# A change to a kernel

A Trainium2 kernel in Tile. Each change is traced through the code before it is run; then its result is given, and at the end why.

## The inputs

From the reference program:

~~~python
D_MODEL = 1024
BATCH = 1
SEQ = 256
DEPTH = 1
MOBA_HEAD_DIM = 64
MOBA_HEADS = (D_MODEL // 2) // MOBA_HEAD_DIM
MOBA_WIDTH = MOBA_HEADS * MOBA_HEAD_DIM
MOBA_BLOCK = 256
MOBA_TOPK = 3
Q_BLOCK = 128
GLA_HEADS = 4
GLA_VAL_DIM = (D_MODEL // 2) // GLA_HEADS
GLA_KEY_DIM = GLA_VAL_DIM // 2
GLA_VWIDTH = GLA_HEADS * GLA_VAL_DIM
GLA_KWIDTH = GLA_HEADS * GLA_KEY_DIM
GLA_GATE_RANK = 16
GLA_GATE_TAU = 16.0
GLA_CHUNK = 64
MIX_WIDTH = MOBA_WIDTH + GLA_VWIDTH
IN_COLS = 3 * MOBA_WIDTH + 2 * GLA_KWIDTH + 2 * GLA_VWIDTH + GLA_GATE_RANK
D_FF = 256 * ((8 * D_MODEL // 3 + 255) // 256)
CONV_WIDTH = 3
ROPE_THETA = 10000.0
EPS = 1e-6
kernel_name = "hymba_moba_gla_convglu"
_drawn_inputs = setup_inputs
def setup_inputs(seed: int = 0) -> dict:
    key = jax.random.key(seed)
    ks = jax.random.split(key, 16)
    f32 = jnp.float32
    D, L = D_MODEL, DEPTH
    nrm = lambda k, shape, fan: jax.random.normal(k, shape, f32) * (fan ** -0.5)
    return {
        "x": jax.random.normal(ks[0], (BATCH, SEQ, D), f32),
        "attn_norm_g": 1.0 + 0.02 * jax.random.normal(ks[1], (L, D), f32),
        "w_in": nrm(ks[2], (L, D, IN_COLS), D),
        "w_gate_up": nrm(ks[3], (L, GLA_GATE_RANK, GLA_KWIDTH), GLA_GATE_RANK),
        "b_gate": 0.1 * jax.random.normal(ks[4], (L, GLA_KWIDTH), f32),
        "gla_norm_g": 1.0 + 0.02 * jax.random.normal(ks[5], (L, GLA_HEADS, GLA_VAL_DIM), f32),
        "w_out": nrm(ks[6], (L, MIX_WIDTH, D), MIX_WIDTH),
        "ffn_norm_g": 1.0 + 0.02 * jax.random.normal(ks[7], (L, D), f32),
        "w_ffn_up": nrm(ks[8], (L, D, 2 * D_FF), D),
        "conv_w": nrm(ks[9], (L, CONV_WIDTH, 2 * D_FF), CONV_WIDTH),
        "conv_b": 0.02 * jax.random.normal(ks[10], (L, 2 * D_FF), f32),
        "w_ffn_down": nrm(ks[11], (L, D_FF, D), D_FF),
        "final_norm_g": 1.0 + 0.02 * jax.random.normal(ks[12], (D,), f32),
    }
def setup_inputs(seed=0):
    import zlib
    import numpy as np
    out = dict(_drawn_inputs(seed))
    spreads = {}
    factors = {'attn_norm_g': 2.83,
     'b_gate': 3.184,
     'gla_norm_g': 6.462,
     'ffn_norm_g': 4.105,
     'conv_b': 4.192,
     'final_norm_g': 2.892}
    for name, (base, spread) in spreads.items():
        noise = np.random.default_rng([zlib.crc32(name.encode()), seed]).standard_normal(out[name].shape)
        drawn = base * np.exp(spread * noise) if base else spread * noise
        out[name] = __import__('jax').numpy.asarray(drawn.astype(out[name].dtype))
    for name, factor in factors.items():
        out[name] = (out[name] * factor).astype(out[name].dtype)
    return out
~~~

## The kernel

This version passes the check below. Parts that the changes do not touch are left out, as marked.

~~~python
from contextlib import ExitStack
import numpy as np
import concourse.bass as bass
import concourse.tile as tile
from concourse import mybir
from concourse._compat import with_exitstack
F32 = mybir.dt.float32
F32R = mybir.dt.float32r
I32 = mybir.dt.int32
AF = mybir.ActivationFunctionType
ALU = mybir.AluOpType
D = 1024
S = 256
KT = 8
HM, HD = 8, 64
HG, DK, DV = 4, 64, 128
RANK = 16
WARM = 7
TAU = 16.0
DFF = 2816
NP = DFF // 128
EPS = 1e-6
NG = 256 + RANK + 256
LEVELS = [32, 16, 8, 4, 2, 1, 64]
P_FG, P_BG, P_CW, P_CB = 0, 8, 10, 10 + 3 * 2 * NP
NPAR = P_CB + 2 * NP
@with_exitstack
def trunk_kernel(ctx: ExitStack, tc: tile.TileContext, xT_d, wG_d, w5_d, wo_d, up_d, dn_d,
                 par_d, gla_g_d, fin_g_d, wgu_d, cos_d, sin_d, causal_d, lvl_d, ident_d, out_d):
    nc = tc.nc
    V, A, T, DMA = nc.vector, nc.scalar, nc.tensor, nc.sync
    ctx.enter_context(tc.manual_schedule(engines={mybir.EngineType.PE}))
    const = ctx.enter_context(tc.tile_pool(name="const", bufs=1))
    ring = ctx.enter_context(tc.tile_pool(name="ring", bufs=1))
    main = ctx.enter_context(tc.tile_pool(name="main", bufs=1))
    ps_acc = ctx.enter_context(tc.tile_pool(name="ps_acc", bufs=4, space=bass.MemoryType.PSUM))
    ps_att = ctx.enter_context(tc.tile_pool(name="ps_att", bufs=4, space=bass.MemoryType.PSUM))
    def acc():
        return ps_acc.tile([128, 512], F32, name="acc")
    def att():
        return ps_att.tile([128, 512], F32, name="att")
    par = const.tile([128, NPAR], F32, name="par")
    cos = const.tile([128, S], F32, name="cos")
    sin = const.tile([128, S], F32, name="sin")
    causal = const.tile([128, 256], F32, name="causal")
    lvl = const.tile([128, len(LEVELS), 32], F32, name="lvl")
    ident = const.tile([128, 128], F32, name="ident")
    id64 = const.tile([128, 64], F32, name="id64")
    wgu = const.tile([RANK, 256], F32, name="wgu")
    ones = const.tile([128, 128], F32, name="ones")
    eps = const.tile([128, 1], F32, name="eps")
    nc.gpsimd.memset(ones, 1.0)
    nc.gpsimd.memset(eps, EPS)
    warm = const.tile([128, 128], F32, name="warm")
    V.memset(warm, 0.0)
    wp = att()
    def warming(n, w):
        for _ in range(n):
            T.matmul(wp[:, :w], warm, warm[:, :w], start=True, stop=True)
# ... lines 60 to 66 stand in the diff
            for a in range(0, self.n, self.piece):
                DMA.dma_start(self.raw[:, a:a + self.piece], self.src[:, a:a + self.piece])
# ... lines 69 to 78 stand in the diff
            self.split_hi(a, b)
            self.split_lo(a, b)
        def view(self, w):
            k = self.n // w
            return (self.hi[:, :self.n].rearrange("p (k w) -> p k w", k=k),
                    self.lo[:, :self.n].rearrange("p (k w) -> p k w", k=k))
    def mm3(out, sh, sl, mh, ml, first, last, **kw):
        T.matmul(out, sh, mh, start=first, stop=False, **kw)
        T.matmul(out, sh, ml, start=False, stop=False, **kw)
        T.matmul(out, sl, mh, start=False, stop=last, **kw)
    slots = []
    first_use = []
    for s in range(4):
        slots.append(Slot(wG_d[:, 2 * s:2 * s + 2, :].rearrange("p k w -> p (k w)"), 2 * NG))
# ... lines 93 to 99 stand in the diff
            slots.append(Slot(wo_d[kh, jg], 2048))
            first_use.append(48 + 8 * kh + 4 * jg)
    ups = []
    for i in range(NP):
        ups.append(Slot(up_d[i], 2048))
    items = slots + ups
    nload = [0]
    def load_next():
        if nload[0] < len(items):
            items[nload[0]].load()
            nload[0] += 1
    xg = main.tile([128, KT + KT * S], F32, name="xg")
    pag = xg[:, :KT]
    xT = xg[:, KT:].rearrange("p (k t) -> p k t", k=KT)
    ah = main.tile([128, KT, S], F32R, name="ah", tag="ah")
    al = main.tile([128, KT, S], F32R, name="al", tag="al")
    xsqs = main.tile([128, KT, S], F32, name="xsqs", tag="mh")
    ml = main.tile([128, KT, S], F32R, name="ml")
    rsx = main.tile([128, 8], F32, name="rsx")
    slots[0].raw = ring.tile([128, 2048], F32, name="raw", bufs=RAW)
    def load_x(q, k0, k1):
        a, b = (KT + S * k0 if k0 else 0), KT + S * k1
        q.dma_start(xg[:, a:b], xT_d[:, a:b])
    with tc.manual_schedule(engines={mybir.EngineType.Activation}):
        load_x(A, 0, 1)
        load_x(A, 1, 2)
        A.preload_act_table_set("natural_log_exp_and_others")
    for a, b in ((0, 272), (272, NG), (NG, 2 * NG)):
        DMA.dma_start(slots[0].raw[:, a:b], slots[0].src[:, a:b])
    nload[0] = 1
    load_x(DMA, 2, 4)
    load_next()
    load_x(DMA, 4, 6)
# ... lines 133 to 138 stand in the diff
                               op0=ALU.mult, op1=ALU.subtract)
    def rsqrt_t(r, ss, n, tmp):
        v, t = tmp
        V.tensor_scalar(v, ss, 1.0 / n, EPS, op0=ALU.mult, op1=ALU.add)
        A.activation(t, ss, AF.Ln, scale=1.0 / n, bias=eps)
        A.activation(r, t, AF.Exp, scale=-0.5)
        V.tensor_mul(t, r, r)
        V.scalar_tensor_tensor(t, t, -0.5, v, op0=ALU.mult, op1=ALU.mult)
        V.scalar_tensor_tensor(r, t, 1.5, r, op0=ALU.add, op1=ALU.mult)
    def rsqrt(r, ss, n, tmp):
        v, t = tmp
        V.tensor_scalar(v, ss, 1.0 / n, EPS, op0=ALU.mult, op1=ALU.add)
        V.tensor_scalar(t.bitcast(I32), v.bitcast(I32), 1, None, op0=ALU.logical_shift_right)
        yield
        V.tensor_scalar(r.bitcast(I32), t.bitcast(I32), -1.0, float(0x5F3759DF),
                        op0=ALU.mult, op1=ALU.add)
        for _ in range(3):
            V.tensor_mul(t, r, r)
            yield
            V.scalar_tensor_tensor(t, t, -0.5, v, op0=ALU.mult, op1=ALU.mult)
            V.scalar_tensor_tensor(r, t, 1.5, r, op0=ALU.add, op1=ALU.mult)
# ... lines 160 to 166 stand in the diff
    AT = at.tile([128, 8, 128], F32, name="ATf")
# ... lines 168 to 185 stand in the diff
    glag = at.tile([128, 512], F32, name="glag")
    sm = at.tile([128, 64], F32, name="sm")
    def rstd(tt):
        return rsx[:, tt:tt + 1]
    st = {}
    def xsq(n):
        A.activation(xsqs[:, 2 * n:2 * n + 2], xT[:, 2 * n:2 * n + 2], AF.Square)
    def xadd(n):
        V.tensor_add(xsqs[:, 0:2], xsqs[:, 0:2], xsqs[:, 2 * n:2 * n + 2])
    def xsum():
        s1 = at.tile([128, S], F32, name="s1")
        V.tensor_add(s1, xsqs[:, 0], xsqs[:, 1])
        st["s1"] = s1
        st["mh"] = main.tile([128, KT, S], F32R, name="mh", tag="mh")
    def xnorm():
        p = att()
        for tt in range(2):
            T.matmul(p[:, tt:tt + 1], st["s1"][:, tt * 128:(tt + 1) * 128], ones[:, 0:1],
                     start=True, stop=True)
        rsqrt_t(rsx[:, 0:2], p[:, 0:2], D, (rsx[:, 4:6], rsx[:, 6:8]))
    def xrow():
        p = att()
# ... lines 208 to 215 stand in the diff
        A.activation(gqk[:, tt, 272:528], b[:, :256], AF.Copy, scale=rstd(tt))
    def g_transpose_lr():
        p = att()
        for tt in range(2):
            T.transpose(p[:RANK, tt * 128:(tt + 1) * 128], gqk[:, tt, 256:272], ident)
# ... lines 221 to 232 stand in the diff
                               op0=ALU.mult, op1=ALU.mult)
        V.tensor_add(id64, ident[:, 0:64], ident[:, 64:128])
        dg = at.tile([128, 2, 2, 2], F32, name="dg")
# ... lines 236 to 243 stand in the diff
            T.matmul(p[:, pr * S:(pr + 1) * S], wgu[:, pr * 128:(pr + 1) * 128], lrT,
                     start=True, stop=True)
        st["z"] = p
    def g_gate():
        z = st["z"]
        e = at.tile([128, 512], F32, name="e", bufs=2)
        mn = at.tile([128, 512], F32, name="d", bufs=2)
        for pr in range(2):
            b = par[:, P_BG + pr:P_BG + pr + 1]
            A.activation(e[:, pr * S:(pr + 1) * S], z[:, pr * S:(pr + 1) * S], AF.Abs, bias=b)
            V.tensor_scalar(mn[:, pr * S:(pr + 1) * S], z[:, pr * S:(pr + 1) * S], b, 0.0,
                            op0=ALU.add, op1=ALU.min)
        A.activation(e, e, AF.Exp, scale=-1.0)
        A.activation(e, e, AF.Ln, bias=1.0)
        st["mn"], st["ln"] = mn, e
    def g_scan():
        la = at.tile([128, 512], F32, name="d", bufs=2)
        V.tensor_sub(la, st["mn"], st["ln"])
        V.tensor_tensor_scan(Gc, resets, la, 0.0, op0=ALU.mult, op1=ALU.add)
    lv = {}
    def lvl_a(l):
# ... lines 265 to 278 stand in the diff
        e = lv[l]
        kt, qt = kts[l % 2], qts[l % 2]
# ... lines 281 to 307 stand in the diff
        p = st["lv", l]
        if b == 64:
            A.activation(AT[0:64, :, 64:128], p[0:64].rearrange("p (i t) -> p i t", i=8), AF.Copy)
            return
        n = 32 // b
        o = ATd.rearrange("p i (n two b) -> p i n two b", two=2, b=b)[:, :, :, 1, :]
        m = lvl[:, l].bitcast(I32).rearrange("p (n b) -> p n b", b=b)[:, None].to_broadcast([128, 8, n, b])
        V.copy_predicated(o, m, p[:, :256].rearrange("p (i n b) -> p i n b", i=8, b=b))
    def lvl_join():
        A.activation(AT[64:128, :, 64:128], ATd[64:128], AF.Copy)
        A.activation(AT[0:64, :, 0:64], ATd[0:64], AF.Copy)
    def l128_a():
        d = at.tile([128, 2, 128], F32, name="d", bufs=2)
        e = at.tile([128, 2, 2, 128], F32, name="e", bufs=2)
        G4 = Gc.rearrange("p (a b t) -> p a b t", a=2, b=2)
        V.tensor_sub(d, G4[:, :, 0, 127:128].to_broadcast([128, 2, 128]), G4[:, :, 0, :])
        A.activation(e[:, 0], d, AF.Exp, scale=1.0 / TAU)
        A.activation(e[:, 1], G4[:, :, 1, :], AF.Exp, scale=1.0 / TAU)
        lv["128"] = e
    def l128_b():
# ... lines 328 to 336 stand in the diff
            T.matmul(p[:, pr * 256:(pr + 1) * 256], kts[1][:, pr * 128:(pr + 1) * 128],
                     qt128[:, pr].rearrange("p h t -> p (h t)"), start=True, stop=True)
        A.activation(AT01.rearrange("p a t -> p (a t)"), p, AF.Copy)
    def gv_evac(tt):
        A.activation(gv[:, tt], st["gv"][tt], AF.Copy, scale=rstd(tt))
    def gr_evac(tt):
        A.activation(gr[:, tt], st["r"][tt], AF.Silu, scale=rstd(tt))
    def g_av(tt):
        p = att()
        for h in range(HG):
            pr, hh = divmod(h, 2)
            o = p[:, h * DV:(h + 1) * DV]
            vs = slice(h * DV, (h + 1) * DV)
            if tt == 1:
                T.matmul(o, AT01[:, pr * 2 + hh], gv[:, 0, vs], start=True, stop=False)
            i = (pr * 2 + tt) * 2 + hh
            T.matmul(o, AT[:, i], gv[:, tt, vs], start=(tt == 0), stop=True)
        st["o", tt] = p
    def g_norm(tt):
        p = st["o", tt]
        c = 16 * tt
        jk = at.tile([128, 512], F32, name="e", bufs=2)
        for h in range(HG):
            A.activation(jk[:, h * DV:(h + 1) * DV], p[:, h * DV:(h + 1) * DV], AF.Square,
                         accum_out=sm[:, c + h:c + h + 1])
        rsqrt_t(sm[:, c + 4:c + 8], sm[:, c:c + 4], DV, (sm[:, c + 8:c + 12], sm[:, c + 12:c + 16]))
        y = at.tile([128, 512], F32, name="y", bufs=2)
        for h in range(HG):
            hs = slice(h * DV, (h + 1) * DV)
            V.scalar_tensor_tensor(y[:, hs], p[:, hs], sm[:, c + 4 + h:c + 5 + h], glag[:, hs],
# ... lines 367 to 377 stand in the diff
        V.tensor_mul(y, y, gr[:, tt])
        for h in range(HG):
            T.transpose(p[:, h * 128:(h + 1) * 128], y[:, h * 128:(h + 1) * 128], ident)
        pv = p.rearrange("p (h t) -> p h t", h=4)
        ts = slice(tt * 128, (tt + 1) * 128)
# ... lines 383 to 438 stand in the diff
            h = 2 * pr + hh
            pt = st["pt", h]
            o = p[64 * hh:64 * hh + 64, :S]
            vs = slice(64 * h, 64 * h + 64)
            T.matmul(o, mv[:, 0, vs], pt[:, 0:256], start=True, stop=False)
            T.matmul(p[64 * hh:64 * hh + 64, 128:256], mv[:, 1, vs], pt[:, 256:384],
                     start=False, stop=True)
        mh = st["mh"]
        A.activation(mh[:, pr], p[:, :S], AF.Copy)
        V.tensor_sub(ml[:, pr], p[:, :S], mh[:, pr])
# ... lines 449 to 510 stand in the diff
            sl.alloc()
        xsplit(k)
        if k == 1:
            xsq(0)
        sl.split(a, a + NG)
    slots[0].alloc()
    V.tensor_copy(slots[0].hi[:, :272], slots[0].raw[:, :272])
    xsplit(0)
    slots[0].split_hi(272, NG)
    slots[0].split_lo(0, 272)
    slots[0].split_lo(272, NG)
    for k in range(1, 5):
# ... lines 523 to 542 stand in the diff
    names = ["G", "q", "k", "v", "gv", "r"]
    for q in range(48):
        g, k = divmod(q, 8)
        emit(q)
        if k == 0:
            if g == 0:
                st["G"] = [(acc(), att()) for _ in range(2)]
            else:
                st[names[g]] = [acc() for _ in range(2)]
        if g == 0:
            h_, l_ = slots[k // 2].view(NG)
            kk = k % 2
        else:
# ... lines 556 to 565 stand in the diff
                for c, (c0, c1) in enumerate(((0, 272), (272, 528))):
                    for tt in range(2):
                        T.matmul(st["G"][tt][c][:, :c1 - c0], sta[:, k, tt * 128:(tt + 1) * 128],
# ... lines 569 to 575 stand in the diff
            sl = al[:, k, tt * 128:(tt + 1) * 128]
            mm3(st[names[g]][tt], sh, sl, h_[:, kk], l_[:, kk], k == 0, k == KT - 1)
    hh_ = main.tile([128, KT, S], F32R, name="hh", tag="ah")
    hl_ = main.tile([128, KT, S], F32R, name="hl", tag="al")
    wacc = [acc() for _ in range(4)]
    sq = {}
    for q in range(48, 64):
        ph, j = divmod(q - 48, 8)
        emit(q)
        if q == 56:
            ctx.enter_context(tc.manual_schedule())
        o = wacc[j % 4][:, (j // 4) * S:(j // 4 + 1) * S]
        h_, l_ = slots[14 + 2 * ph + j // 4].view(512)
        cs = slice((j % 4) * 128, (j % 4 + 1) * 128)
        for kk in range(4):
            k = 4 * ph + kk
            mm3(o, h_[:, kk, cs], l_[:, kk, cs], st["mh"][:, k], ml[:, k],
                ph == 0 and kk == 0 and j < 4, ph == 1 and kk == 3, skip_group_check=True)
        if ph == 1:
            if j == 0:
                ap_.close()
                ff = ctx.enter_context(tc.tile_pool(name="ffn", bufs=1, reuse_waits="tile"))
                sqs = ff.tile([128, KT, S], F32, name="sqs", tag="big")
            if j % 4 == 0:
                ups[j // 4].alloc()
            hT = xT
            piece = (j % 4 * 512, j % 4 * 512 + 512) if j < 6 else None
            if piece:
                ups[j // 4].split_hi(*piece)
            V.tensor_add(hT[:, j], o, xT[:, j])
            A.activation(hh_[:, j], hT[:, j], AF.Copy, scale=par[:, P_FG + j:P_FG + j + 1])
            if piece:
                ups[j // 4].split_lo(*piece)
            V.scalar_tensor_tensor(hl_[:, j], hT[:, j], par[:, P_FG + j:P_FG + j + 1], hh_[:, j],
                                   op0=ALU.mult, op1=ALU.subtract)
            A.activation(sqs[:, j], hT[:, j], AF.Square)
    downs = {}
    def dload(i):
        d = ff.tile([128, D], F32, name="draw", bufs=3)
        DMA.dma_start(d, dn_d[i])
        downs[i] = [d]
    def dhi(i):
        hi = ff.tile([128, D], F32R, name="dhi", bufs=4)
        lo = ff.tile([128, D], F32R, name="dlo", bufs=4)
        A.activation(hi, downs[i][0], AF.Copy)
        downs[i] += [hi, lo]
    def dlo(i):
        d, hi, lo = downs[i]
        V.tensor_sub(lo, d, hi)
# ... lines 625 to 629 left out
    def ffn_stat_a():
        p = acc()
        for tt in range(2):
            T.matmul(p[:, tt:tt + 1], s1[:, tt * 128:(tt + 1) * 128], ones[:, 0:1], start=True, stop=True)
        rs = ff.tile([128, 8], F32, name="rs")
        st["rs"] = rs
        return rsqrt(rs[:, 0:2], p[:, 0:2], D, (rs[:, 2:4], rs[:, 4:6]))
    def ffn_stat_c():
        rs = st["rs"]
        p2 = acc()
        for tt in range(2):
            T.matmul(p2[:, tt * 128:(tt + 1) * 128], rs[:, tt:tt + 1].to_broadcast([128, 128]), ident,
                     start=True, stop=True)
        A.activation(rb, p2[:, :S], AF.Copy)
    upo, cv, gg = {}, {}, {}
    SPLIT_BANKS = (0, NP - 1)
    def up_alloc(i):
        if i in SPLIT_BANKS:
            upo[i] = [att()[:, :S], att()[:, :S]]
        else:
            p = att()
            upo[i] = [p[:, :S], p[:, S:], p]
    def up_mm(i, half, ks):
        h_, l_ = ups[i].view(256)
        cs = slice(half * 128, half * 128 + 128)
        for k in ks:
            mm3(upo[i][half], h_[:, k, cs], l_[:, k, cs], hh_[:, k], hl_[:, k], k == 0, k == KT - 1)
    def conv_u(i, a):
        u = us[i % 3]
        if a is None:
            V.tensor_tensor(u[:, :, 2:], upo[i][2].rearrange("p (a t) -> p a t", a=2),
                            rb[:, None, :].to_broadcast([128, 2, S]), op=ALU.mult)
        else:
            V.tensor_mul(u[:, a, 2:], upo[i][a], rb)
    def conv_a(i, a):
        u = us[i % 3]
        if i not in cv:
            cv[i] = ff.tile([128, 2, S], F32, name="c", bufs=3)
        m = a * NP + i
        A.activation(cv[i][:, a], u[:, a, 2:], AF.Identity, bias=par[:, P_CB + m:P_CB + m + 1],
                     scale=par[:, P_CW + 2 * 2 * NP + m:P_CW + 2 * 2 * NP + m + 1])
    def conv_b(i, a):
        c, u = cv[i], us[i % 3]
        m = a * NP + i
        for w in (1, 0):
            wc = P_CW + w * 2 * NP + m
            V.scalar_tensor_tensor(c[:, a], u[:, a, w:w + S], par[:, wc:wc + 1], c[:, a],
                                   op0=ALU.mult, op1=ALU.add)
        if a == 0:
            A.activation(c[:, 0], c[:, 0], AF.Silu)
    def gate_hi(i):
        c = cv[i]
        V.tensor_mul(c[:, 0], c[:, 0], c[:, 1])
        gh = ff.tile([128, S], F32R, name="gh", bufs=4)
        gl = ff.tile([128, S], F32R, name="gl", bufs=4)
        A.activation(gh, c[:, 0], AF.Copy)
# ... lines 686 to 691 left out
    def down_mm(i, tt, n):
        gh, gl = gg[i]
        _, hi, lo = downs[i]
        ts = slice(tt * 128, (tt + 1) * 128)
        hs = slice(*PIECES[tt][n])
        mm3(dacc[tt, n], gh[:, ts], gl[:, ts], hi[:, hs], lo[:, hs], False, i == NP - 1,
            skip_group_check=True)
    def residual(tt, n):
        a, b = PIECES[tt][n]
        dacc[tt, n] = (acc() if n < 2 else att())[:, :b - a]
        for c in range(a, b, 128):
            T.matmul(dacc[tt, n][:, c - a:c - a + 128], hT[:, c // 128, tt * 128:(tt + 1) * 128],
                     ident, is_transpose=True, start=c == a, stop=False, skip_group_check=True)
    DOWN = [(tt, n) for tt in range(2) for n in range(len(PIECES[tt]))]
    def hi(n, p):
        if p == 0:
            ups[n].alloc()
        ups[n].split_hi(1024 * p, 1024 * p + 1024)
    def lo(n, p):
        ups[n].split_lo(1024 * p, 1024 * p + 1024)
# ... lines 712 to 718 left out
    for ks in (range(KT - 1), (KT - 1,)):
# ... lines 720 to 722 left out
    ups[1].split_hi(1024, 2048)
    hi(2, 0)
    ups[1].split_lo(1024, 2048)
    s1 = ff.tile([128, S], F32, name="s1")
    V.tensor_reduce(s1, sqs.rearrange("p k t -> p t k"), axis=mybir.AxisListType.X, op=ALU.add)
    hi(2, 1)
    lo(2, 0)
    lo(2, 1)
    dload(1)
    DMA.dma_start(finb, fin_g_d)
    up_alloc(1)
    up_mm(1, 0, range(KT))
    steps = ffn_stat_a()
    up_mm(1, 1, range(KT))
    hi(3, 0)
    hi(3, 1)
    for n, _ in enumerate(steps):
        if n < 4:
            ups[3].split_lo(512 * n, 512 * n + 512)
    dload(2)
    up_alloc(2)
    up_mm(2, 0, range(KT))
    hi(4, 0)
    lo(4, 0)
    hi(4, 1)
    ffn_stat_c()
    up_mm(2, 1, range(KT))
    lo(4, 1)
# ... lines 751 to 762 left out
    up_mm(3, 0, range(KT))
    up_mm(3, 1, range(KT))
    for d in DOWN:
        residual(*d)
    hi(5, 0)
# ... lines 768 to 770 left out
    lo(5, 0)
    hi(5, 1)
# ... lines 773 to 778 left out
    lo(5, 1)
# ... lines 780 to 782 left out
    for i in range(4, NP):
# ... lines 784 to 787 left out
        for half in ((0, 1) if i < NP - 1 else (1, 0)):
            up_mm(i, half, range(KT))
# ... lines 790 to 793 left out
        if nxt:
            hi(i + 2, 0)
        conv_u(i - 1, None)
        ids(i - 1)
        if nxt:
            lo(i + 2, 0)
            hi(i + 2, 1)
# ... lines 801 to 803 left out
        if nxt:
            lo(i + 2, 1)
# ... lines 806 to 837 left out
    for tt in range(2):
# ... lines 839 to 842 left out
        for n, (a, b) in enumerate(PIECES[tt]):
# ... lines 844 to 846 left out
            A.activation(jk[:, :b - a], d, AF.Square, scale=D ** -0.5, accum_out=ss)
            if n == 0:
                V.tensor_scalar(v, ss, EPS, None, op0=ALU.add)
# ... lines 850 to 854 left out
        A.activation(r, ss, AF.Abs_reciprocal_sqrt, bias=vb)
        V.tensor_scalar(vn, ss, vb, -0.5, op0=ALU.add, op1=ALU.mult)
        V.scalar_tensor_tensor(t, r, vn, r, op0=ALU.mult, op1=ALU.mult)
        V.scalar_tensor_tensor(r, t, 1.5, r, op0=ALU.add, op1=ALU.mult)
# ... lines 859 to 866 left out
def _layout(inputs):
# ... lines 868 to 885 left out
    par = f(np.concatenate(cols, axis=0).T)
# ... lines 887 to 891 left out
    cos = np.concatenate([c32, c32] * 2, axis=1).T.astype(np.float32)
    sin = np.concatenate([-s32, s32] * 2, axis=1).T.astype(np.float32)
    i = np.arange(128)
    causal = np.where(i[:, None] >= i[None, :], 0.0, -1e30).astype(np.float32)
    causal = np.concatenate([np.zeros_like(causal), causal], axis=1)
    lvl = np.zeros((128, len(LEVELS), 32), np.float32)
# ... lines 898 to 904 left out
def kernel(**inputs):
# ... lines 906 to 909 left out
    for name, a in _layout(inputs).items():
        arrays[f"in_{name}"] = a
        args.append(nc.dram_tensor(f"in_{name}", a.shape, mybir.dt.from_np(a.dtype),
                                   kind="ExternalInput").ap())
    args.append(nc.dram_tensor("out_y", (S, D), F32, kind="ExternalOutput").ap())
# ... lines 915 to 918 left out
~~~

## The check

Each version is built for the chip and then run in the instruction-level simulator with its race detector on. The run must end, and the outputs must be finite and agree with the reference within bounds. A version can fail by a data race, a semaphore race, a deadlock, NaN or inf, wrong values, a read of memory that it has not written, or a refusal by the build. The simulator fills memory that was never written with NaN and refuses most reads of bytes that still belong to an earlier tile. Tile gives a tile its slot at its first write; tiles of one tag take their slots in the order in which the code first writes them, while other ready work may be reordered; a deadlock over slots is found when the kernel is built.

## Change 1, to the kernel above

~~~diff
--- before.py
+++ after.py
@@ -60,7 +60,8 @@
     warming(WARM, 128)
     RAW, SPL = 4, 3
     class Slot:
-        def __init__(self, src, n, pieces=1):
+        def __init__(self, src, n, pieces=1, halves=False):
+            self.halves = halves
             self.src, self.n, self.piece = src, n, n // pieces
         def load(self):
             self.raw = ring.tile([128, 2048], F32, name="raw", bufs=RAW)
@@ -69,10 +70,19 @@
         def alloc(self):
             self.hi = ring.tile([128, 2048], F32R, name="hi", bufs=SPL)
             self.lo = ring.tile([128, 2048], F32R, name="lo", bufs=SPL)
+        def cut(self, t, a, b, i, gather):
+            if not self.halves:
+                return t[:, a:b]
+            if gather:
+                return t[:, a:b].rearrange("p (m r i d) -> p m r i d", r=4, i=2, d=32)[:, :, :, i]
+            return t[:, a:b].rearrange("p (m i r d) -> p m r i d", r=4, i=2, d=32)[:, :, :, i]
         def split_hi(self, a, b):
-            A.activation(self.hi[:, a:b], self.raw[:, a:b], AF.Copy)
+            for i in range(2 if self.halves else 1):
+                A.activation(self.cut(self.hi, a, b, i, False), self.cut(self.raw, a, b, i, True), AF.Copy)
         def split_lo(self, a, b):
-            V.tensor_sub(self.lo[:, a:b], self.raw[:, a:b], self.hi[:, a:b])
+            for i in range(2 if self.halves else 1):
+                V.tensor_sub(self.cut(self.lo, a, b, i, False), self.cut(self.raw, a, b, i, True),
+                             self.cut(self.hi, a, b, i, False))
             if b == self.n:
                 load_next()
         def split(self, a, b):
@@ -93,7 +103,7 @@
         first_use.append(2 * s)
     for g in range(5):
         for h in range(2):
-            slots.append(Slot(w5_d[g, h], 2048, 2 if g == 0 else 1))
+            slots.append(Slot(w5_d[g, h], 2048, 2 if g == 0 else 1, g < 2))
             first_use.append(8 * (g + 1) + 4 * h)
     for kh in range(2):
         for jg in range(2):
@@ -133,6 +143,8 @@
     load_next()
     load_x(DMA, 6, 8)
     load_next()
+    for dst, src in ((ident, ident_d), (cos, cos_d), (sin, sin_d), (par, par_d), (wgu, wgu_d)):
+        DMA.dma_start(dst, src)
     def xsplit(k):
         A.activation(ah[:, k], xT[:, k], AF.Copy, scale=pag[:, k:k + 1])
         V.scalar_tensor_tensor(al[:, k], xT[:, k], pag[:, k:k + 1], ah[:, k],
@@ -160,7 +172,7 @@
     ap_ = ctx.enter_context(ExitStack())
     at = ap_.enter_context(tc.tile_pool(name="attn", bufs=1))
     gqk = at.tile([128, 2, NG], F32, name="gqk")
-    gqT = at.tile([128, 2, S], F32, name="gqT")
+    gqP = at.tile([128, 2, 2, S], F32, name="gqP")
     gkT = at.tile([128, 2, S], F32, name="gkT")
     Gc = at.tile([128, 512], F32, name="Gc")
     ATd = at.tile([128, 8, 64], F32, name="ATd")
@@ -168,18 +180,22 @@
     AT01 = at.tile([128, 4, 128], F32, name="AT01")
     lrT = at.tile([RANK, S], F32, name="lrT")
     kts = [at.tile([128, 512], F32, name=f"kt{i}") for i in range(2)]
-    qts = [at.tile([128, 4, 2, 64], F32, name=f"qt{i}") for i in range(2)]
+    qts = [at.tile([128, 2, 256], F32, name=f"qt{i}") for i in range(2)]
     qt128 = at.tile([128, 2, 2, 128], F32, name="qt128")
     resets = at.tile([128, 512], F32, name="y", bufs=2)
     nc.gpsimd.memset(resets, 1.0)
     nc.gpsimd.memset(resets.rearrange("p (n t) -> p n t", t=128)[:, :, 0:1], 0.0)
     for i in range(2):
         nc.gpsimd.memset(kts[i], 0.0)
-        nc.gpsimd.memset(qts[i], 0.0)
-    nc.gpsimd.memset(qt128, 0.0)
+    nc.gpsimd.memset(gqP, 0.0)
     nc.gpsimd.memset(AT[64:128, :, 0:64], 0.0)
-    mqT = at.tile([128, 4, S], F32, name="mqT")
-    mkT = at.tile([128, 4, S], F32, name="mkT")
+    mqT = at.tile([128, 2, 2, S], F32, name="mqT")
+    mkT = at.tile([128, 2, 2, S], F32, name="mkT")
+    sin2 = at.tile([128, 2, S], F32, name="sin2")
+    sgn = at.tile([128, 2], F32, name="sgn")
+    for i in range(4):
+        for j in range(2):
+            nc.gpsimd.memset(sgn[32 * i:32 * i + 32, j:j + 1], 1.0 if (i + j) % 2 else -1.0)
     mv = at.tile([128, 2, 512], F32, name="mv")
     gv = at.tile([128, 2, 512], F32, name="gv")
     gr = at.tile([128, 2, 512], F32, name="gr")
@@ -208,8 +224,9 @@
         for tt in range(2):
             T.matmul(p[:, tt * 128:(tt + 1) * 128], rstd(tt).to_broadcast([128, 128]), ident,
                      start=True, stop=True)
-        for t in (cos, sin):
-            V.tensor_mul(t, t, p[:, :S])
+        V.tensor_mul(cos, cos, p[:, :S])
+        for i in range(2):
+            V.scalar_tensor_tensor(sin2[:, i], sin, sgn[:, i:i + 1], p[:, :S], op0=ALU.mult, op1=ALU.mult)
     def g_evac(tt):
         a, b = st["G"][tt]
         A.activation(gqk[:, tt, 0:272], a[:, :272], AF.Copy, scale=rstd(tt))
@@ -221,12 +238,17 @@
         A.activation(lrT, p[:RANK, :S], AF.Copy)
     def g_transpose(which):
         p = att()
-        o, dst, sc = ((0, gqT, DK ** -0.5), (272, gkT, 1.0))[which]
+        o = (0, 272)[which]
         for pr in range(2):
             for tt in range(2):
                 c = pr * S + tt * 128
                 T.transpose(p[:, c:c + 128], gqk[:, tt, o + pr * 128:o + (pr + 1) * 128], ident)
-        A.activation(dst.rearrange("p a t -> p (a t)"), p, AF.Copy, scale=sc)
+        if which:
+            A.activation(gkT.rearrange("p a t -> p (a t)"), p, AF.Copy)
+        else:
+            for h in range(2):
+                ps = slice(64 * h, 64 * h + 64)
+                A.activation(gqP[ps, h].rearrange("p a t -> p (a t)"), p[ps], AF.Copy, scale=DK ** -0.5)
     def g_diag():
         dgp = at.tile([128, 2, 256], F32, name="e", bufs=2)
         V.scalar_tensor_tensor(dgp, gqk[:, :, 0:256], DK ** -0.5, gqk[:, :, 272:528],
@@ -236,8 +258,8 @@
         for tt in range(2):
             V.tensor_reduce(dg[:, :, tt, :], dgp[:, tt].rearrange("p (a h d) -> p a h d", a=2, h=2),
                             axis=mybir.AxisListType.X, op=ALU.add)
-        for i in range(8):
-            A.activation(ATd[:, i], id64, AF.Copy, scale=dg.rearrange("p a b c -> p (a b c)")[:, i:i + 1])
+        V.tensor_tensor(ATd, id64[:, None, :].to_broadcast([128, 8, 64]),
+                        dg.rearrange("p a b (c u) -> p (a b c) u", u=1).to_broadcast([128, 8, 64]), op=ALU.mult)
     def g_gate_mm():
         p = att()
         for pr in range(2):
@@ -265,14 +287,18 @@
         b = LEVELS[l]
         d = at.tile([128, 512], F32, name="d", bufs=2)
         e = at.tile([128, 512], F32, name="e", bufs=2)
+        n = 256 // b
         dv = d.rearrange("p (n two b) -> p n two b", two=2, b=b)
+        ev = e.rearrange("p (n two b) -> p n two b", two=2, b=b)
         gvw = Gc.rearrange("p (n two b) -> p n two b", two=2, b=b)
-        n = 256 // b
         piv = gvw[:, :, 0, b - 1:b]
-        pb = piv.to_broadcast([128, n, b])
-        V.tensor_sub(dv[:, :, 0, :], pb, gvw[:, :, 0, :])
-        V.tensor_sub(dv[:, :, 1, :], gvw[:, :, 1, :], pb)
-        A.activation(e, d, AF.Exp, scale=1.0 / TAU)
+        if b == 1:
+            V.tensor_sub(dv[:, :, 1, :], gvw[:, :, 1, :], piv)
+        else:
+            V.tensor_sub(d.rearrange("p (n c) -> p n c", n=n), Gc.rearrange("p (n c) -> p n c", n=n),
+                         piv.to_broadcast([128, n, 2 * b]))
+            A.activation(ev[:, :, 0, :], dv[:, :, 0, :], AF.Exp, scale=-1.0 / TAU)
+        A.activation(ev[:, :, 1, :], dv[:, :, 1, :], AF.Exp, scale=1.0 / TAU)
         lv[l] = e
     def lvl_b(l):
         b = LEVELS[l]
@@ -281,27 +307,26 @@
         def blk(x):
             return x.rearrange("p (n two b) -> p n two b", two=2, b=b)
         gk_ = gkT.rearrange("p a t -> p (a t)")
-        gq_ = gqT.rearrange("p a t -> p (a t)")
-        V.tensor_mul(blk(kt)[:, :, 0, :], blk(gk_)[:, :, 0, :], blk(e)[:, :, 0, :])
-        for h in range(2):
-            ps = slice(64 * h, 64 * h + 64)
-            o = qt[ps, :, h, :].rearrange("p g (n b) -> p g n b", b=b)
-            q_ = gq_[ps].rearrange("p (g n two b) -> p g n two b", g=4, two=2, b=b)[:, :, :, 1, :]
-            e_ = e[ps].rearrange("p (g n two b) -> p g n two b", g=4, two=2, b=b)[:, :, :, 1, :]
-            V.tensor_mul(o, q_, e_)
+        if b > 1:
+            V.tensor_mul(blk(kt)[:, :, 0, :], blk(gk_)[:, :, 0, :], blk(e)[:, :, 0, :])
+        n = 256 // b
+        q_ = gqP.rearrange("p h a (n two b) -> p h (a n) two b", two=2, b=b)[:, :, :, 1, :]
+        V.tensor_mul(qt.rearrange("p h (n b) -> p h n b", b=b), q_,
+                     blk(e)[:, None, :, 1, :].to_broadcast([128, 2, n, b]))
     def lvl_c(l):
-        kt, qt = kts[l % 2], qts[l % 2]
+        kt = kts[l % 2] if LEVELS[l] > 1 else gkT.rearrange("p a t -> p (a t)")
+        qt = qts[l % 2]
         p = att()
         if LEVELS[l] == 64:
             for g in range(4):
                 T.matmul(p[0:64, g * 128:(g + 1) * 128], kt[:, g * 128:g * 128 + 64],
-                         qt[:, g].rearrange("p h t -> p (h t)"), start=True, stop=True)
+                         qt[:, :, g * 64:(g + 1) * 64], start=True, stop=True)
         else:
             for g in range(4):
                 for j in range(2):
                     T.matmul(p[64 * j:64 * j + 64, g * 64:(g + 1) * 64],
                              kt[:, g * 128 + 64 * j:g * 128 + 64 * j + 64],
-                             qt[:, g, :, 32 * j:32 * j + 32], start=True, stop=True)
+                             qt[:, :, g * 64 + 32 * j:g * 64 + 32 * j + 32], start=True, stop=True)
         st["lv", l] = p
     def lvl_d_(l):
         b = LEVELS[l]
@@ -328,9 +353,8 @@
         e = lv["128"]
         kt = kts[1].rearrange("p (a t) -> p a t", a=4)
         V.tensor_mul(kt[:, 0:2], gkT[:, :, 0:128], e[:, 0])
-        for h in range(2):
-            ps = slice(64 * h, 64 * h + 64)
-            V.tensor_mul(qt128[ps, :, h, :], gqT[ps, :, 128:256], e[ps, 1])
+        V.tensor_mul(qt128.rearrange("p a h t -> p h a t"), gqP[:, :, :, 128:256],
+                     e[:, None, 1].to_broadcast([128, 2, 2, 128]))
     def l128_c():
         p = att()
         for pr in range(2):
@@ -367,11 +391,10 @@
                                    op0=ALU.mult, op1=ALU.mult)
         st["y", tt] = y
     def g_tail():
-        with tc.manual_schedule(engines={mybir.EngineType.Activation}):
-            for tt in range(2):
-                g_norm(tt)
-            for tt in range(2):
-                gr_evac(tt)
+        for tt in range(2):
+            g_norm(tt)
+        for tt in range(2):
+            gr_evac(tt)
     def g_out(tt):
         p = att()
         y = st["y", tt]
@@ -383,56 +406,53 @@
         mh = st["mh"]
         A.activation(mh[:, 4:8, ts], pv, AF.Copy)
         V.tensor_sub(ml[:, 4:8, ts], pv, mh[:, 4:8, ts])
-    def rope_a(which, n):
-        qs = at.tile([128, 512], F32, name="qs", bufs=2)
-        for i in range(4):
-            a, b = 32 * i, 32 * (i ^ 1)
-            A.activation(qs[a:a + 32], st["qk"[which]][n][b:b + 32], AF.Copy)
-        st["rope", which, n] = qs.rearrange("p (a t) -> p a t", a=2)
-    def rope_b(which, n):
-        qs = st["rope", which, n]
-        o = (mqT, mkT)[which][:, 2 * n:2 * n + 2]
-        p = st["qk"[which]][n].rearrange("p (a t) -> p a t", a=2)
-        V.tensor_tensor(o, p, cos[:, None, :].to_broadcast([128, 2, S]), op=ALU.mult)
-        V.tensor_tensor(qs, qs, sin[:, None, :].to_broadcast([128, 2, S]), op=ALU.mult)
-        V.tensor_add(o, o, qs)
+    def rope(which, n):
+        p = st["qk"[which]][n]
+        o = (mqT, mkT)[which][:, n]
+        r = at.tile([128, 2, S], F32, name="ro")
+        pv = p.rearrange("p (a t) -> p a t", a=2)
+        V.tensor_tensor(r, pv, sin2, op=ALU.mult)
+        V.tensor_tensor(o, pv, cos[:, None, :].to_broadcast([128, 2, S]), op=ALU.mult)
+        for i in range(2):
+            V.tensor_add(o[:, i], o[:, i], r[:, 1 - i])
     def mv_evac(tt):
         A.activation(mv[:, tt], st["v"][tt], AF.Copy, scale=rstd(tt))
-    def m_scores(pr):
-        for hh in range(2):
-            st["s", 2 * pr + hh] = att()
+    def m_scores(n):
+        for h in range(4 * n, 4 * n + 4):
+            st["s", h] = att()
         for c0, c1 in ((0, 128), (128, 384)):
-            for hh in range(2):
-                ps = slice(64 * hh, 64 * hh + 64)
-                T.matmul(st["s", 2 * pr + hh][:, c0:c1], mqT[ps, pr, c0:c0 + 128], mkT[ps, pr, 0:c1 - c0],
-                         start=True, stop=True)
-    def m_softmax1(h):
-        with tc.high_priority():
-            p = st["s", h]
-            mx = at.tile([128, 8], F32, name="mx", bufs=4)
-            for i, (a, b) in enumerate(((0, 128), (128, 384))):
-                V.tensor_tensor_reduce(p[:, a:b], p[:, a:b], causal[:, 256 - (b - a):], 1.0, -3e38, ALU.add, ALU.max,
-                                       mx[:, i:i + 1])
-            V.tensor_scalar(mx[:, 2:4], mx[:, 0:2], -(HD ** -0.5), None, op0=ALU.mult)
-            pe = at.tile([128, 384], F32, name="pe", bufs=3)
-            for i, (a, b) in enumerate(((0, 128), (128, 384))):
-                A.activation(pe[:, a:b], p[:, a:b], AF.Exp, bias=mx[:, 2 + i:3 + i], scale=HD ** -0.5,
-                             accum_out=mx[:, 4 + i:5 + i])
-            st["mx", h], st["pe", h] = mx, pe
-    def m_softmax2(h):
+            for i in range(2):
+                for r in range(4):
+                    ps = slice(32 * r, 32 * r + 32)
+                    T.matmul(st["s", 4 * n + r][:, c0:c1], mqT[ps, n, i, c0:c0 + 128], mkT[ps, n, i, 0:c1 - c0],
+                             start=i == 0, stop=i == 1, tile_position=(32 * r, 0))
+    def m_max(h):
+        p = st["s", h]
+        mx = at.tile([128, 8], F32, name="mx", bufs=4)
+        for i, (a, b) in enumerate(((0, 128), (128, 384))):
+            V.tensor_tensor_reduce(p[:, a:b], p[:, a:b], causal[:, 256 - (b - a):], -(HD ** -0.5), 3e38,
+                                   ALU.add, ALU.min, mx[:, i:i + 1])
+        st["mx", h] = mx
+    def m_exp(h):
+        p, mx = st["s", h], st["mx", h]
+        pe = at.tile([128, 384], F32, name="pe", bufs=3)
+        for i, (a, b) in enumerate(((0, 128), (128, 384))):
+            A.activation(pe[:, a:b], p[:, a:b], AF.Exp, bias=mx[:, i:i + 1], scale=-1.0,
+                         accum_out=mx[:, 4 + i:5 + i])
+        st["pe", h] = pe
+    def m_div(h):
         mx, pe = st["mx", h], st["pe", h]
         V.reciprocal(mx[:, 6:8], mx[:, 4:6])
         A.activation(pe[:, 0:128], pe[:, 0:128], AF.Copy, scale=mx[:, 6:7])
         V.tensor_scalar(pe[:, 128:384], pe[:, 128:384], mx[:, 7:8], None, op0=ALU.mult)
     def m_pt(h):
-        with tc.high_priority():
-            p = att()
-            pe = st["pe", h]
-            for c in range(3):
-                T.transpose(p[:, c * 128:(c + 1) * 128], pe[:, c * 128:(c + 1) * 128], ident)
-            pt = at.tile([128, 384], F32, name="pt", bufs=3)
-            A.activation(pt, p[:, :384], AF.Copy)
-            st["pt", h] = pt
+        p = att()
+        pe = st["pe", h]
+        for c in range(3):
+            T.transpose(p[:, c * 128:(c + 1) * 128], pe[:, c * 128:(c + 1) * 128], ident)
+        pt = at.tile([128, 384], F32, name="pt", bufs=3)
+        A.activation(pt, p[:, :384], AF.Copy)
+        st["pt", h] = pt
     def m_av(pr):
         p = att()
         for hh in range(2):
@@ -449,62 +469,63 @@
     plan = {}
     def on(q, f, *a):
         plan.setdefault(q, []).append((f, a))
-    for dst, src, q in ((ident, ident_d, 1), (par, par_d, 3), (wgu, wgu_d, 4), (cos, cos_d, 4),
-                        (sin, sin_d, 4), (lvl, lvl_d, 10), (causal, causal_d, 14), (glag, gla_g_d, 24)):
-        on(q, DMA.dma_start, dst, src)
-    on(9, xnorm)
-    on(10, xrow)
-    for tt in range(2):
-        on(16, rope_a, 0, tt)
-        on(24, rope_a, 1, tt)
-    on(10, g_evac, 0)
-    on(10, g_evac, 1)
-    on(10, g_transpose_lr)
-    on(11, g_transpose, 0)
-    on(11, g_transpose, 1)
-    on(16, g_diag)
-    on(12, g_gate_mm)
-    on(12, g_gate)
-    on(14, g_scan)
-    for l in range(7):
-        b = 21 + 11 * l // 4
-        on(b, lvl_a, l)
-        on(b + 1, lvl_b, l)
-        on(b + 4, lvl_c, l)
-        on(b + 5, lvl_d_, l)
-    on(b + 5, lvl_join)
-    on(39, l128_a)
-    on(42, l128_b)
-    on(44, l128_c)
-    for tt in range(2):
-        on(19 + 3 * tt, rope_b, 0, tt)
-        on(27 + tt, rope_b, 1, tt)
-        on(32, mv_evac, tt)
-        on(40, gv_evac, tt)
-    for h in range(HM):
-        b = 30 + 3 * h // 2
-        if h % 2 == 0:
-            on(b, m_scores, h // 2)
-        on(b + 1, m_softmax1, h)
-        on(b + 2, m_softmax2, h)
-        on(b + 4, m_pt, h)
-        if h % 2:
-            on(b + 7, m_av, h // 2)
-    on(46, g_av, 0)
-    on(46, g_av, 1)
-    on(49, g_tail)
-    for tt in range(2):
-        on(53 + tt, g_out, tt)
-    for n, sl in enumerate(slots[5:], 5):
-        q0 = first_use[n]
-        qa = max(0, q0 - 7)
-        if n >= SPL:
-            qa = max(qa, first_use[n - SPL + 1])
-        on(qa, sl.alloc)
-        on(qa, sl.split, 0, sl.n // 2)
-        on(qa + (3 if q0 - qa > 4 else 1), sl.split, sl.n // 2, sl.n)
-    first = ExitStack()
-    first.enter_context(tc.manual_schedule(engines={mybir.EngineType.Activation, mybir.EngineType.DVE}))
+    def hi(n, *ps):
+        for p in ps:
+            if p == 0:
+                slots[n].alloc()
+            slots[n].split_hi(1024 * p, 1024 * p + 1024)
+    def lo(n, *ps):
+        for p in ps:
+            slots[n].split_lo(1024 * p, 1024 * p + 1024)
+    def do(*fs):
+        for f, *a in fs:
+            f(*a)
+    for q, f in (
+            (2, lambda: do((gsplit, 6), (xsq, 2), (gsplit, 7), (xsq, 3))),
+            (4, lambda: do((hi, 4, 0), (lo, 4, 0), (xadd, 1), (xadd, 2), (xadd, 3), (xsum,), (hi, 4, 1), (lo, 4, 1))),
+            (6, lambda: do((hi, 5, 0, 1),)),
+            (9, lambda: do((xnorm,), (lo, 5, 0), (g_evac, 0), (g_evac, 1), (hi, 6, 0), (lo, 5, 1))),
+            (10, lambda: do((DMA.dma_start, lvl, lvl_d))),
+            (11, lambda: do((xrow,),)),
+            (12, lambda: do((g_transpose_lr,), (g_transpose, 0), (g_transpose, 1), (hi, 6, 1), (lo, 6, 0))),
+            (13, lambda: do((g_gate_mm,), (g_gate,))),
+            (14, lambda: do((g_scan,), (lo, 6, 1), (hi, 7, 0), (DMA.dma_start, causal, causal_d))),
+            (15, lambda: do((g_diag,), (hi, 7, 1))),
+            (16, lambda: do((lvl_a, 0), (lo, 7, 0), (hi, 8, 0))),
+            (17, lambda: do((rope, 0, 0),)),
+            (18, lambda: do((lvl_a, 1), (lvl_b, 0), (lo, 7, 1), (hi, 8, 1))),
+            (19, lambda: do((rope, 0, 1),)),
+            (20, lambda: do((lo, 8, 0), (lo, 8, 1), (hi, 9, 0))),
+            (21, lambda: do((lvl_c, 0), (lvl_b, 1), (lvl_a, 2), (hi, 9, 1))),
+            (23, lambda: do((lvl_d_, 0), (lvl_b, 2))),
+            (24, lambda: do((lvl_c, 1), (lo, 9, 0), (hi, 10, 0), (lvl_a, 3), (DMA.dma_start, glag, gla_g_d))),
+            (25, lambda: do((rope, 1, 0), (lvl_d_, 1), (hi, 10, 1))),
+            (26, lambda: do((rope, 1, 1),)),
+            (27, lambda: do((lvl_c, 2), (lo, 9, 1), (lvl_d_, 2))),
+            (28, lambda: do((lo, 10, 0), (hi, 11, 0))),
+            (29, lambda: do((m_scores, 0), (m_max, 0), (m_exp, 0), (m_max, 1), (m_exp, 1), (m_div, 0))),
+            (30, lambda: do((m_max, 2), (m_exp, 2), (m_div, 1), (m_max, 3), (m_exp, 3), (m_div, 2))),
+            (31, lambda: do((m_pt, 0), (lvl_b, 3), (m_div, 3), (lvl_a, 4), (hi, 11, 1), (lo, 10, 1))),
+            (32, lambda: do((m_pt, 1), (lvl_c, 3), (mv_evac, 0), (mv_evac, 1), (lvl_b, 4))),
+            (33, lambda: do((m_pt, 2), (m_pt, 3), (lvl_d_, 3), (hi, 12, 0), (lo, 11, 0))),
+            (34, lambda: do((lvl_c, 4), (m_av, 0), (lo, 11, 1), (lvl_d_, 4), (lvl_a, 5), (hi, 12, 1))),
+            (35, lambda: do((m_av, 1), (lvl_b, 5))),
+            (36, lambda: do((lvl_c, 5), (m_scores, 1), (m_max, 4), (m_exp, 4), (m_max, 5), (m_exp, 5), (m_div, 4))),
+            (37, lambda: do((m_max, 6), (m_exp, 6), (m_div, 5), (m_max, 7), (m_exp, 7), (m_div, 6), (lo, 12, 0))),
+            (38, lambda: do((m_pt, 4), (m_div, 7), (lvl_d_, 5), (lvl_join,), (hi, 13, 0), (lo, 12, 1))),
+            (39, lambda: do((m_pt, 5), (lvl_a, 6))),
+            (40, lambda: do((m_pt, 6), (m_pt, 7), (gv_evac, 0), (gv_evac, 1), (lvl_b, 6), (lo, 13, 0), (hi, 13, 1))),
+            (41, lambda: do((lvl_c, 6), (m_av, 2), (lvl_d_, 6), (l128_a,))),
+            (42, lambda: do((m_av, 3), (l128_b,), (lo, 13, 1), (hi, 14, 0))),
+            (44, lambda: do((l128_c,), (lo, 14, 0), (hi, 14, 1), (lo, 14, 1))),
+            (46, lambda: do((g_av, 0), (g_av, 1), (g_norm, 0), (g_norm, 1), (hi, 15, 0), (lo, 15, 0))),
+            (47, lambda: do((gr_evac, 0), (gr_evac, 1), (hi, 15, 1), (lo, 15, 1))),
+            (49, lambda: do((hi, 16, 0), (lo, 16, 0), (hi, 16, 1), (lo, 16, 1))),
+            (50, lambda: do((g_out, 0),)),
+            (51, lambda: do((g_out, 1),)),
+            (53, lambda: do((hi, 17, 0), (lo, 17, 0), (hi, 17, 1), (lo, 17, 1)))):
+        on(q, f)
+    ctx.enter_context(tc.manual_schedule(engines={mybir.EngineType.Activation, mybir.EngineType.DVE}))
     def gsplit(k):
         sl, a = slots[k // 2], NG * (k % 2)
         if k % 2 == 0:
@@ -523,20 +544,6 @@
         gsplit(k)
     xsq(1)
     gsplit(5)
-    def first_group(q):
-        if q == 1:
-            gsplit(6)
-            xsq(2)
-            gsplit(7)
-            xsq(3)
-        if q == 3:
-            slots[4].alloc()
-            slots[4].split(0, 1024)
-            for n in range(1, 4):
-                xadd(n)
-            xsum()
-            slots[4].split(1024, 2048)
-            first.close()
     def emit(q):
         for f, a in plan.get(q, []):
             f(*a)
@@ -556,10 +563,11 @@
             h_, l_ = slots[4 + 2 * (g - 1) + k // 4].view(512)
             kk = k % 4
         if g in (1, 2):
-            for pr in range(4):
-                cs = slice(pr * 128, pr * 128 + 128)
-                mm3(st[names[g]][pr // 2][:, (pr % 2) * S:(pr % 2 + 1) * S], h_[:, kk, cs], l_[:, kk, cs],
-                    ah[:, k], al[:, k], k == 0 and pr % 2 == 0, k == KT - 1, skip_group_check=True)
+            for n in range(2):
+                for i in range(2):
+                    cs = slice(n * 256 + i * 128, n * 256 + i * 128 + 128)
+                    mm3(st[names[g]][n][:, i * S:(i + 1) * S], h_[:, kk, cs], l_[:, kk, cs], ah[:, k], al[:, k],
+                        k == 0 and i == 0, k == KT - 1, skip_group_check=True)
             continue
         if g == 0:
             for n, (mov, sta) in enumerate(((h_, ah), (h_, al), (l_, ah))):
@@ -569,7 +577,6 @@
                                  mov[:, kk, c0:c1], start=k == 0 and n == 0, stop=k == KT - 1 and n == 2)
                 if k in (0, 1) and n != 1:
                     warming(2, 64)
-            first_group(q)
             continue
         for tt in range(2):
             sh = ah[:, k, tt * 128:(tt + 1) * 128]
~~~

### Trace

1. The diff, hunk by hunk.
- `Slot` gains `halves` and `cut`; slots 4 to 7 (g < 2) are written as two strided halves of `hi`/`lo`.
- The constant loads move ahead of the loop.
- `gqP` [128,2,2,256] replaces `gqT`; `qts` becomes [128,2,256]; the memsets move; `sin2` and `sgn` are new; `mqT`/`mkT` are [128,2,2,256].
- `xrow`, `g_transpose`, `g_diag` and the level functions are recast over both heads at once.
- `g_tail` loses its own schedule.
- `rope` replaces `rope_a`/`rope_b`; `m_scores(n)` opens four `att` tiles; the softmax is split into `m_max`, `m_exp`, `m_div`.
- The plan becomes an explicit list; Activation and DVE are put under `manual_schedule` for good; `first_group` goes; the q/k matmuls take `n, i` column ranges.

2. Does `halves` keep q and k consistent? `cut` reads raw as `(m r i d)` and writes `(m i r d)` in blocks of 256. The matmul takes columns `n * 256 + i * 128`, so partitions are (r, d) and the half i sits on the free axis. Both q and k get it (slots 4-5 and 6-7). A 1024 piece is four whole m blocks, so the pieces cover the tile. Consistent.

3. Are the signs of `rope` right? `sin` holds -s on even 32-blocks and +s on odd ones. `sgn` for j=0 is -1 on even i and +1 on odd i, so `sin2[:,0]` is +s everywhere and `sin2[:,1]` is -s. `V.tensor_add(o[:, i], o[:, i], r[:, 1 - i])` gives o0 = p0·cos - p1·s and o1 = p1·cos + p0·s, the wanted rotation. Each product has one PSUM input, which the Trainium skill permits.

4. Do the row tiles of `m_scores` collide? r = 0..3 use rows 32r, and the skill's PSUM page forbids different row tiles in one bank at the same time. Each r writes its own `st["s", 4 * n + r]`, a separate [128,512] fp32 tile of 2 KiB, one bank. No collision.

5. Weight slots, SPL = 3. `hi(n, 0)` needs slot n-3 to be finished. Slot 4 at q=4: slot 1 ends at 3. Slot 8 at 16: slot 5 ends at 15. Slot 12 at 33: slot 9 ends at 31. Slot 17 at 53: slot 14 ends at 51. Readiness: slot 7 is first used at 20 and `(lo, 7, 1)` is at 18; slot 10 is used from 32 and `(lo, 10, 1)` is at 31; slot 17 is used from 60 and split at 53. The later `def hi(n, p)` rebinds the name only after the q loop, so the lambdas see the right one. Closed.

6. `ps_acc`, four banks. G and q fill four at q=8; k at 16 takes those freed by `g_evac` at 9; v at 24 follows `rope` 0 at 17 and 19; gv at 32 follows 25 and 26; r at 40 follows `mv_evac` at 32. No shortage.

7. `pe` has bufs=3. `m_exp(3)` at q=30 is the fourth, and `pe` 0 is last read by `m_pt(0)` at 31. Is that a cycle? The transposes of `m_pt(0)` need `m_div(0)`, ahead of `m_exp(3)` on both ACT and DVE, and an `att` bank, freed by `m_exp(0)`. PE reaches them without `m_exp(3)`: the v matmuls of 29 and 30 use slot 9, complete at 27. ACT merely waits. `pt` (bufs=3) at 33 waits likewise for `m_av(0)` at 34: PE gets there through `lvl_c(4)`, whose `lvl_b(4)` is at 32. No cycle.

8. `ps_att`, four banks, in written order. Early: `wp`, two G tiles and `xnorm` make four, and `wp` is last used at q=1. At 27 `lvl_c(2)` is closed by `lvl_d_(2)` in the same entry. At 29 `m_scores(0)` opens four with nothing else live. At 32 `lvl_c(3)` is live to 33, with few others. At 34 `lvl_c(4)` closes in the same entry; `m_av(1)` at 35 is evacuated at once.
At 36: `(lvl_c, 5), (m_scores, 1), (m_max, 4), ...`. `lvl_c(5)` writes its tile first, and `st["lv", 5]` is read only by `(lvl_d_, 5)` at 38. `m_scores(1)` then needs four more: five live tiles for four banks.

9. Can anything free a bank in time? PE is manual from the start, so its order is fixed: the eight-plus matmuls of `lvl_c(5)`, then for c block 0, i=0, r = 0, 1, 2, 3. s4, s5 and s6 take the three remaining banks. The r=3 matmul is the first write of s7 and must wait for a release.
- s4, s5, s6 are released only after `m_max` and `m_exp`. `m_max(4)` reads `p[:, 0:128]`, which needs the i=1, r=0 matmul, behind r=3 on PE. So they cannot be released.
- `st["lv", 5]` is released after `V.copy_predicated(o, m, ...)`, since `LEVELS[5]` is 1 and not the 64 branch. That is a DVE instruction emitted at 38, behind `m_max(4)` on DVE.

10. Is DVE held to that order? `ctx.enter_context(tc.manual_schedule(engines={mybir.EngineType.Activation, mybir.EngineType.DVE}))` is entered before the loop, and nothing printed leaves it; the old scope ended with `first.close()` at q=3, which the diff deletes. `tc.high_priority()` is gone also. So `copy_predicated` cannot move ahead of `m_max(4)`. The cycle is PE (s7) → bank of lv 5 → DVE `copy_predicated` → DVE `m_max(4)` → PE (i=1, r=0), behind s7. It holds on every schedule.

11. The first set at 29 escapes because `lvl_d_(2)` is issued at 27, before `m_scores(0)`. The second has its level evacuation two entries late. The `acc` pool is separate and cannot lend a bank.

12. A further fault: `(gr_evac, 0)` stands at q=47. q=47 is g=5, k=7, and `emit(q)` runs before the r matmuls of that trip. `gr_evac` thus reads `st["r"]` with k = 0..6 only, missing 128 of 1024 terms; it was called at 49 before. `gv_evac` at 40 is fine, as gv ends at 39. This lies behind the blocked q=36.

13. Remaining places: `kts[1]` for level 5 is not used (`gkT` serves as stationary, and the zero-interleaved head layout comes from `gqP`, zeroed by memset). `ATd` is filled by `g_diag` at 15 before `lvl_d_(0)` at 23. The `e` tag has two buffers, and each `lvl_b` precedes the second following `lvl_a`. The four `mx` buffers recycle after `m_div` 0 to 3, issued by 31, before `m_max(4)` at 36.

14. Ranking: the five-tile demand on four `ps_att` banks at q=36 is certain and is found when the slots are assigned at the build. The early `gr_evac` would show only if the build got past it. The forecast is a deadlock.

Verdict before the run: it deadlocks (chance of passing: 3 in 100).

### Result

The version deadlocked.

~~~text
DeadlockException: Deadlock detected!
Tile raw_1049 (needed by I-1050, InstDMACopy from kernel.py::69) is waiting for a slot of tag 'raw' (without tag= or offset=, a tile's tag is its name) of pool 'ring' (bufs=4); all of that tag's slots are held by raw_619, raw_753, raw_855, raw_930.
Tile att_970 (needed by I-974, InstMatmult from kernel.py::427) is waiting for a slot of tag 'att' (without tag= or offset=, a tile's tag is its name) of pool 'ps_att' (bufs=4); all of that tag's slots are held by att_958, att_967, att_968, att_969.
If the tiles on a line above must be live at the same time, raise bufs= for their tag or give some of them another tag.
  line 922, in kernel: with tile.TileContext(nc) as tc:
~~~

## Trying a fix

Steps 8 to 10 found it: att_958 is level 5's tile, att_967 to att_969 are scores 4 to 6, and att_970 is the fourth score tile, wanted by I-974. raw_1049 is held up behind the blocked splits. Step 12's early gr_evac is mended too.

~~~diff
--- before.py
+++ after.py
@@ -511,7 +511,8 @@
             (34, lambda: do((lvl_c, 4), (m_av, 0), (lo, 11, 1), (lvl_d_, 4), (lvl_a, 5), (hi, 12, 1))),
             (35, lambda: do((m_av, 1), (lvl_b, 5))),
-            (36, lambda: do((lvl_c, 5), (m_scores, 1), (m_max, 4), (m_exp, 4), (m_max, 5), (m_exp, 5), (m_div, 4))),
+            (36, lambda: do((lvl_c, 5), (lvl_d_, 5), (m_scores, 1), (m_max, 4), (m_exp, 4), (m_max, 5), (m_exp, 5),
+                            (m_div, 4))),
             (37, lambda: do((m_max, 6), (m_exp, 6), (m_div, 5), (m_max, 7), (m_exp, 7), (m_div, 6), (lo, 12, 0))),
-            (38, lambda: do((m_pt, 4), (m_div, 7), (lvl_d_, 5), (lvl_join,), (hi, 13, 0), (lo, 12, 1))),
+            (38, lambda: do((m_pt, 4), (m_div, 7), (lvl_join,), (hi, 13, 0), (lo, 12, 1))),
             (39, lambda: do((m_pt, 5), (lvl_a, 6))),
             (40, lambda: do((m_pt, 6), (m_pt, 7), (gv_evac, 0), (gv_evac, 1), (lvl_b, 6), (lo, 13, 0), (hi, 13, 1))),
@@ -520,5 +521,6 @@
             (44, lambda: do((l128_c,), (lo, 14, 0), (hi, 14, 1), (lo, 14, 1))),
             (46, lambda: do((g_av, 0), (g_av, 1), (g_norm, 0), (g_norm, 1), (hi, 15, 0), (lo, 15, 0))),
-            (47, lambda: do((gr_evac, 0), (gr_evac, 1), (hi, 15, 1), (lo, 15, 1))),
+            (47, lambda: do((hi, 15, 1), (lo, 15, 1))),
+            (48, lambda: do((gr_evac, 0), (gr_evac, 1))),
             (49, lambda: do((hi, 16, 0), (lo, 16, 0), (hi, 16, 1), (lo, 16, 1))),
             (50, lambda: do((g_out, 0),)),
~~~

The copy_predicated of level 5 now precedes m_max(4) on DVE and needs only lvl_c(5), so its bank frees for the fourth score tile. At 48 gr_evac sees all eight k terms, before g_out(0) at 50 and before wacc[2] is first written at 50. The waits on pe and pt at 37 and 40 recount without a cycle. What remains is a fault in the many recast access patterns that the build never reached. Chance of passing: 85 in 100.

The patched version passed the check.

The pass confirms that order and banks now close. Neither hunk was run alone, so the `gr_evac` move rests on the code, and nothing ran on a chip. The patch cures the fault and keeps the change. It gives up the later place of `lvl_d_(5)`: DVE waits for the level matmuls before `m_max(4)`. By the code, moving both `lvl_c(5)` and `lvl_d_(5)` to entry 35, after `lvl_b(5)`, would free the bank too. The forecast's "needs only lvl_c(5)" is too narrow: `copy_predicated` also needs the mask `lvl` and the earlier writes of `ATd`.

## Why change 1 failed

A tile's slot comes back only after its last use, so the last use which must free a slot must not depend, through data, slots or a fixed engine order, on whatever waits for that slot. The deadlock here rests on `bufs=4` and the manual order. Before the change DVE was free of the manual order from q=3 to q=56, and `m_scores` opened two tiles. Second rule: where the full sum is wanted, an accumulator is read after its last matmul; `emit(47)` precedes the k=7 one, and the old plan read it at 49.

On a chip. The build stops while the instructions are being ordered, so no program exists and nothing reaches a chip.

The trace in hindsight. Steps 8 to 10 decided it. True but incomplete is step 13, "each `lvl_b` precedes the second following `lvl_a`" as cover for the `e` tag: that tag is shared also by `g_diag`, `g_gate`, `l128_a` and `g_norm`, so levels alone do not close it; the patched version shows no fault there. Step 9's "eight-plus matmuls of `lvl_c(5)`" is eight exactly (4 times 2). Step 12's early `gr_evac` is real as read, but it was not run. Step 1's "The constant loads move ahead of the loop" is true of five only: `lvl`, `causal` and `glag` are still loaded from the plan, at 10, 14 and 24. Step 1 also counts `xrow` and `g_transpose` among the functions recast over both heads at once, but the change to `xrow` only builds the signed `sin2`, and `g_transpose` now writes q into `gqP` head by head where one copy wrote `gqT`. The message's `raw` line was not foreseen.

To carry over. When a change fixes the engine order by hand or opens more tiles of one tag, count the tiles of that tag that are live at each first write. Where they exceed `bufs`, check that the last use which must free a slot does not wait, through data, slots or the order of an engine, on the instruction that needs that slot.
